# A change to a kernel

A Trainium2 kernel in raw Bass. Each change is traced through the code before it is run; then its result is given, and at the end why.

## The inputs

From the reference program:

~~~python
D_MODEL = 1024
BATCH = 1
SEQ = 128
DEPTH = 2
DEC_BATCH = 1
DEC_SEQ = 512
PAST_LEN = 128
GRID_W = 64
HEAD_DIM = 64
ROPE_BASE = 10000.0
Q_BLOCK = 128
NORM_EPS = 1e-6
NEG_INF = -1e30
DA_HEADS = 4
DA_QK = 32
DA_V = 2 * DA_QK
NA_HEADS = 4
NA_WIN_R = 8
NA_WIN_C = 16
NA_QCOLS = 16
NA_KCOLS = 2 * NA_WIN_C
SW_HEADS = 4
SW_KV_HEADS = 2
SW_WINDOW = 128
SW_BLOCK = SW_WINDOW
MLA_HEADS = 4
MLA_Q_RANK = 256
MLA_KV_RANK = 128
MLA_NOPE = 64
MLA_ROPE = 32
MLA_V = 64
N_BRANCH = 4
BRANCH_WIDTH = D_MODEL // 4
N_EXPERTS = 16
EC_CAPACITY = 2
D_EXPERT = 1024
IN_SIZES = (
    DA_HEADS * 2 * DA_QK, DA_HEADS * 2 * DA_QK, DA_HEADS * DA_V,
    NA_HEADS * HEAD_DIM, NA_HEADS * HEAD_DIM, NA_HEADS * HEAD_DIM,
    SW_HEADS * HEAD_DIM, SW_KV_HEADS * HEAD_DIM, SW_KV_HEADS * HEAD_DIM,
    MLA_Q_RANK, MLA_KV_RANK, MLA_ROPE,
)
IN_DIM = sum(IN_SIZES)
kernel_name = "hybrid_diffusion_prefix_step"
~~~

The reference program's inputs, by name, type and shape:

~~~text
x_prompt: float32 [1, 128, 1024]
x_sample: float32 [1, 512, 1024]
cache_diff_k: float32 [1, 2, 128, 4, 64]
cache_diff_v: float32 [1, 2, 128, 4, 64]
cache_na_k: float32 [1, 2, 128, 4, 64]
cache_na_v: float32 [1, 2, 128, 4, 64]
cache_swa_k: float32 [1, 2, 128, 2, 64]
cache_swa_v: float32 [1, 2, 128, 2, 64]
cache_mla_ckv: float32 [1, 2, 128, 128]
cache_mla_kpe: float32 [1, 2, 128, 32]
c: float32 [1, 1024]
c_ctx: float32 [1024]
w_mod: float32 [2, 1024, 6144]
b_mod: float32 [2, 6144]
g_norm1: float32 [2, 1024]
g_norm2: float32 [2, 1024]
w_in: float32 [2, 1024, 2464]
da_lambda: float32 [2, 4, 32]
da_subln: float32 [2, 64]
na_rpb: float32 [2, 4, 15, 31]
sw_sink: float32 [2, 4]
mla_q_norm: float32 [2, 256]
mla_w_uq: float32 [2, 256, 384]
mla_kv_norm: float32 [2, 128]
mla_w_ukv: float32 [2, 128, 512]
w_gate: float32 [2, 1024, 4096]
w_branch: float32 [2, 4, 256, 1024]
w_out: float32 [2, 1024, 1024]
w_router: float32 [2, 1024, 16]
w_e_gate: float32 [2, 16, 1024, 1024]
w_e_up: float32 [2, 16, 1024, 1024]
w_e_down: float32 [2, 16, 1024, 1024]
g_final: float32 [1024]
~~~

## The kernel

This version passes the check below. Parts that the changes do not touch are left out, as marked.

~~~python
import math
from contextlib import ExitStack
import numpy as np
import concourse.bass as bass
from concourse import mybir
F32 = mybir.dt.float32
F32R = mybir.dt.float32r
U32 = mybir.dt.uint32
ALU = mybir.AluOpType
ACT = mybir.ActivationFunctionType
AX = mybir.AxisListType
D, L, P = 1024, 2, 128
NS, NP = 512, 128
T = (NS + NP) // P
TS = NS // P
KD = D // P
GRID_W, HEADS, HD, DQK = 64, 4, 64, 32
NOPE, ROPE_D = 64, 32
DM_ = NOPE + ROPE_D
QR, KVR = 256, 128
NE, DE, CAP_S, CAP_P = 16, 1024, 64, 16
CAP = CAP_S + CAP_P
EPS = 1e-6
IN_DIM = 2464
AQ, AK, AV, BQ, BK, BV, CQ, CK, CV, DCQ, DCKV, DKPE = (
    0, 256, 512, 768, 1024, 1280, 1536, 1792, 1920, 2048, 2304, 2432)
DRQ = DKPE - NOPE
NEG = -1e30
LAM_INIT = [0.8 - 0.6 * math.exp(-0.3 * l) for l in range(L)]
NW = 512
KC = 2
NQ = KD // KC
RING = 8
HIGH = 4
WIN_N = [512, 512, 512, 512, IN_DIM - 2048]
N_MOD = 6 * D // NW
NG_IN, NG_GATE = 5, 8
CH_MOD = NQ * N_MOD * L
CH_IN, CH_GATE = NQ * NG_IN, (NQ + 1) * NG_GATE
CH_DENSE = CH_IN + CH_GATE + 2 * NQ
CH_EXP = 6 * NQ
CH_GATE0 = 2 * NQ
LOOPED = NE // 2 - 1
CH_LAYER = CH_DENSE + NE * CH_EXP
N_CHUNKS = CH_MOD + L * CH_LAYER
SIG = 6
O_COL = {"A": AQ, "B": BQ, "C": CQ, "D": DCQ}
O_BLOCKS = [AQ, AQ + 128, BQ, BQ + 128, CQ, CQ + 128, DCQ, DCQ + 128]
BLOCKS = [("D", 0), ("D", 1), ("D", 2), ("D", 3), ("A", 0), ("B", 0), ("A", 1), ("B", 1), ("C", 0), ("C", 1)]
# ... lines 50 to 72 left out
UNITS, N_PASS = plan_units()
N_UNIT = len(UNITS)
UNIT_OF = {p: i for i, u in enumerate(UNITS) for p in u["passes"]}
FIRST_UNIT = {bi: min(i for i, u in enumerate(UNITS) if u["bi"] == bi) for bi in range(len(BLOCKS))}
LAST_UNIT = {bi: max(i for i, u in enumerate(UNITS) if u["bi"] == bi) for bi in range(len(BLOCKS))}
SCALE = {"A": DQK ** -0.5, "B": HD ** -0.5, "C": HD ** -0.5, "D": DM_ ** -0.5}
PREP_AT = {}
for _bi in range(1, len(BLOCKS)):
    for _g in range(4):
        PREP_AT.setdefault(FIRST_UNIT[_bi - 1] + 1 + _g, []).append((_bi, _g))
A_UNITS = [i for i, u in enumerate(UNITS) if u["br"] == "A"]
B_UNITS = [i for i, u in enumerate(UNITS) if u["br"] == "B"]
N_C = sum(1 for u in UNITS if u["br"] == "C")
C_BEFORE = [sum(1 for u in UNITS[:i] if u["br"] == "C") for i in range(N_UNIT + 1)]
ADDS = [sum(1 for r in range(q) if r // T % 4) for q in range(8 * T + 1)]
A_BEFORE = [sum(1 for a in A_UNITS if a < i) for i in range(N_UNIT + 1)]
TAIL_BEFORE = [sum(1 for u in UNITS[:i] if len(u["kb"]) > 4) for i in range(N_UNIT + 1)]
def segments(u):
    out, col = [], 0
    runs = [(0, 1)] if u["kb"][0] == 0 else []
    rest = [k for k in u["kb"] if k]
    runs.append((rest[0], len(rest)))
    for k0, n in runs:
        a, w = k0 * P, n * P
        while w:
            s = min(w, NW - col % NW)
            out.append((col, a, s))
            col, a, w = col + s, a + s, w - s
    return out
def chunk_no(l, c):
    return CH_MOD + l * CH_LAYER + c
def width_of(g):
    c = (g - CH_MOD) % CH_LAYER
    return WIN_N[-1] if CH_MOD <= g < N_CHUNKS and CH_IN - NQ <= c < CH_IN else NW
def by_pool(g):
    l, c = divmod(g - CH_MOD, CH_LAYER)
    return g >= CH_MOD and g % 4 == 3 and (c >= CH_DENSE or (c < HIGH and l > 0))
LOW_POOL = [sum(map(by_pool, range(g + 1))) for g in range(N_CHUNKS + HIGH)]
LOW_DVE = [g + 1 - LOW_POOL[g] for g in range(N_CHUNKS + HIGH)]
def hybrid_step(nc, x_prompt, x_sample, cache_diff_k, cache_diff_v, cache_na_k, cache_na_v, cache_swa_k,
                cache_swa_v, cache_mla_ckv, cache_mla_kpe, c, c_ctx, w_mod, b_mod, g_norm1, g_norm2, w_in,
                da_lambda, da_subln, na_rpb, sw_sink, mla_q_norm, mla_w_uq, mla_kv_norm, mla_w_ukv, w_gate,
                w_branch, w_out, w_router, w_e_gate, w_e_up, w_e_down, g_final,
                k_ident, k_rope, k_mask_na, k_mask_sw,
                y_prompt, y_sample, new_diff_k, new_diff_v, new_na_k, new_na_v, new_swa_k, new_swa_v,
                new_mla_ckv, new_mla_kpe):
    ctx = ExitStack()
    with ctx:
        def sb(name, shape, dt=F32):
            return ctx.enter_context(nc.sbuf_tensor(name, shape, dt))
        def sem(name):
            return ctx.enter_context(nc.semaphore(name))
        x_dram = nc.dram_tensor("x_resid", (T * P, D), F32, kind="Internal").ap()
        xn_dram = nc.dram_tensor("x_normed", (T * P, D), F32, kind="Internal").ap()
        mod_dram = nc.dram_tensor("mod_rows", (L, 2, 6 * D), F32, kind="Internal").ap()
        rpb_dram = nc.dram_tensor("rpb_padded", (L, HEADS * 15, 127), F32, kind="Internal").ap()
        def over(name, shape, base, first):
            return nc.alloc_sbuf_tensor_at(name, shape, F32R, offset=(base + 31) // 32 * 32 + 4 * first)
        ring_at = nc.sbuf_base
        ring = sb("ring", [P, RING, KC, NW])
        low = over("low", [P, RING, KC, NW], ring_at, 0)
        high = sb("high", [P, HIGH, KC, NW], F32R)
        hT = [sb("hT_high", [P, KD, T * P], F32R), sb("hT_low", [P, KD, T * P], F32R)]
        WORK_N = T * IN_DIM
        work_at = nc.sbuf_base
        work = sb("work", [P, WORK_N])
        ATT_N = 2 * KD * T * P
        att_at = nc.sbuf_base
        att = sb("att", [P, ATT_N])
        u = work[:, :].rearrange("p (m n) -> p m n", m=T)
        merged = work[:, 0:T * D].rearrange("p (m n) -> p m n", m=T)
# ... lines 144 to 216 left out
        ps = [ctx.enter_context(nc.psum_tensor(f"bank{i}", [P, 1024], F32)) for i in range(4)]
        def bank(i, a=0, b=NW):
            return ps[i // 2][:, NW * (i % 2) + a:NW * (i % 2) + b]
        const_in = sem("const_in")
        ring_full = [sem(f"ring_full{i}") for i in range(RING)]
        ring_used = sem("ring_used")
        high_done, low_dve, low_pool = sem("high_done"), sem("low_dve"), sem("low_pool")
# ... lines 224 to 269 left out
        N_CONST = 6 + 2 * L
        N_SMALL = 18
        N_KV = 8
        BUF = 2
        def tok_in(l, m):
            if l == 0:
                return x_sample[0, m * P:(m + 1) * P, :] if m < TS else x_prompt[0]
            return x_dram[m * P:(m + 1) * P, :]
        def xn_of(q):
            return xn_att if q % 2 and q < 2 * L else xn_work
        def xn_store(l, m):
            return 16 * ((3 if m % 2 == 0 else 2) * l + m // 2 + 1)
        def w_chunk(w, n0, width, kq):
            return w.rearrange("(k p) n -> p k n", p=P)[:, kq * KC:(kq + 1) * KC, n0:n0 + width]
        def three(out, lhs, rhs_high, rhs_low, start, stop):
            nc.tensor.matmul(out, lhs[0], rhs_high, start=start, stop=False)
            nc.tensor.matmul(out, lhs[0], rhs_low, start=False, stop=False)
            return nc.tensor.matmul(out, lhs[1], rhs_high, start=False, stop=stop)
        def u_counts(l, g):
            return 13 * l + g // 2 + 1, 12 * l + (g + 1) // 2
        def k_src(br, b, kb):
            if br == "A":
                return c_ka[:, 128 * b:128 * b + 128] if kb == 0 else u[:, kb - 1, AK + 128 * b:AK + 128 * b + 128]
            if br == "B":
                return c_kb[:, 128 * b:128 * b + 128] if kb == 0 else u[:, kb - 1, BK + 128 * b:BK + 128 * b + 128]
            return c_kc[:, :] if kb == 0 else u[:, kb - 1, CK:CK + 128]
        def v_src(un, kb):
            h = un["head"]
            if un["br"] == "D":
                return vmla[:, kb, 64 * h:64 * h + 64]
            if un["br"] == "C":
                h = h // 2
            cv, off = {"A": (c_va, AV), "B": (c_vb, BV), "C": (c_vc, CV)}[un["br"]]
            return cv[:, 64 * h:64 * h + 64] if kb == 0 else u[:, kb - 1, off + 64 * h:off + 64 * h + 64]
        def gain_col(l, w, k, m):
            a = ((l * 2 + w) * KD + k) * 2 + (1 if m < TS else 0)
            return amod[:, a:a + 1]
        def shift_col(l, w, k, m):
            a = ((l * 6 + 3 * w) * KD + k) * 2 + (1 if m < TS else 0)
            return modcol[:, a:a + 1]
        block = ctx.enter_context(nc.Block())
        @block.sync
        def _(sp):
            sp.dma_start(ident[:, :], k_ident).then_inc(const_in, 16)
            with nc.allow_non_contiguous_dma("columns of small vectors"):
                sp.dma_start(cT[:, 0, :], c_ctx.rearrange("(k p) -> p k", p=P)).then_inc(const_in, 16)
                sp.dma_start(cT[:, 1, :], c[0].rearrange("(k p) -> p k", p=P)).then_inc(const_in, 16)
                for w, g in ((0, g_norm1), (1, g_norm2)):
                    for l in range(L):
                        sp.dma_start(gn_col[:, 2 * l + w, :], g[l].rearrange("(k p) -> p k", p=P)).then_inc(const_in, 16)
            sp.dma_start(rope[:, :, :], k_rope.rearrange("(m p) n -> p m n", p=P)).then_inc(const_in, 16)
            sp.dma_start(mask_na[:, :], k_mask_na).then_inc(const_in, 16)
            sp.dma_start(mask_sw[:, :, :], k_mask_sw).then_inc(const_in, 16)
            def fill(slot, src, used, width=NW):
                if used is not None:
                    sp.wait_ge(ring_used, used)
                sp.dma_start(ring[:, slot, :, 0:width], src).then_inc(ring_full[slot], 16)
            for l in range(L):
                w3 = w_mod[l].rearrange("(k p) n -> p k n", p=P)
# ... lines 329 to 335 left out
            for l in range(L):
                if l:
                    sp.wait_ge(ot_tr, 2 * T * l)
                    sp.wait_ge(lg_full, l)
                    sp.wait_ge(on_ready, T * l)
                row = lambda a: a.rearrange("(a n) -> a n", a=1)
                small = [
# ... lines 343 to 352 left out
                for dst, src in small:
                    sp.dma_start(dst, src).then_inc(small_in, 16)
                if l:
                    sp.wait_ge(xe_tr, 2 * NE * (l - 1) + 2)
                for dst, src in [
                    (c_ka, cache_diff_k[0, l].rearrange("t h n -> t (h n)")),
# ... lines 359 to 363 left out
                    (c_ckv, cache_mla_ckv[0, l]),
                    (c_kpe[:, 0:64], cache_mla_ckv[0, l][:, 0:64]),
                    (c_kpe[:, 64:96], cache_mla_kpe[0, l]),
                ]:
                    sp.dma_start(dst, src).then_inc(small_in, 16)
                n = 0
                def cache_out():
                    sp.wait_ge(u_act, 13 * (l + 1))
                    sp.wait_ge(u_dve, 12 * (l + 1))
                    sp.wait_ge(cn_ready, T * (l + 1))
                    for dst, src in [(new_mla_ckv[0, l], u[:, T - 1, DCKV:DCKV + KVR]), (new_mla_kpe[0, l], u[:, T - 1, DKPE:DKPE + ROPE_D])] + [
                            (dst[0, l].rearrange("t h n -> t (h n)"), u[:, T - 1, c0:c0 + h * 64])
                            for dst, c0, h in ((new_diff_k, AK, HEADS), (new_diff_v, AV, HEADS), (new_na_k, BK, HEADS),
                                               (new_na_v, BV, HEADS), (new_swa_k, CK, 2), (new_swa_v, CV, 2))]:
                        sp.dma_start(dst, src).then_inc(kv_out, 16)
                def dense(w, n0, width=NW, chunks=NQ):
                    nonlocal n
                    for kq in range(chunks):
                        if n == CH_IN + RING:
                            cache_out()
                        g = chunk_no(l, n)
                        fill(g % RING, w_chunk(w, n0, width, kq), g - RING + 1, width)
                        n += 1
                for j in range(NG_IN):
                    dense(w_in[l], j * NW, WIN_N[j])
                for j in range(NG_GATE):
                    half, br = j // 4, j % 4
                    dense(w_gate[l], br * D + half * NW)
                    dense(w_branch[l, br], half * NW, chunks=1)
                for j in range(2):
                    dense(w_out[l], j * NW)
                g0 = chunk_no(l, CH_DENSE)
                def matrix(w, n, g, i):
                    for k in range(KD):
                        slot = (g + k) % RING
                        src = w[l].rearrange("e (k p) n -> p e k n", p=P)[:, bass.ds(n, 1), k:k + 1, :]
                        sp.wait_ge(ring_used, i * (2 * CH_EXP) + (g + k - RING + 1))
                        sp.dma_start(ring[:, slot, :, :].rearrange("p h n -> p (h n)"),
                                     src.rearrange("p e k n -> p (e k n)")).then_inc(ring_full[slot], 16)
                def expert(e, i, last=False):
                    g = g0 + CH_GATE0 + e * CH_EXP
                    matrix(w_e_up, i * 2 + e, g, i)
                    if not last:
                        matrix(w_e_gate, i * 2 + (e + 1), g + 2 * NQ, i)
                    matrix(w_e_down, i * 2 + e, g + (2 if last else 4) * NQ, i)
                matrix(w_e_gate, 0, g0, 0)
                with sp.Fori(0, LOOPED) as i:
                    expert(0, i)
                    expert(1, i)
                expert(0, LOOPED)
                expert(1, LOOPED, last=True)
            for j in range(HIGH):
                g = N_CHUNKS + j
                fill(g % RING, w_chunk(w_e_down[L - 1, NE - 1], 0, NW, j), g - RING + 1)
        @block.tensor
        def _(pe):
            mm, tr = nc.tensor.matmul, nc.tensor.transpose
            def split_done(g, i=None):
                s, n = (low_pool, LOW_POOL[g]) if by_pool(g) else (low_dve, LOW_DVE[g])
                if i is None:
                    pe.wait_ge(s, n)
                else:
                    pe.wait_ge(s, i * (2 * CH_EXP // 4 * (1 if by_pool(g) else 3)) + n)
            def turn4(dst, src, done):
                for k in range(4):
                    ins = tr(dst(k), src(k), ident[:, :])
                ins.then_inc(done, 1)
            pe.wait_ge(const_in, 16 * N_CONST)
            pe.wait_ge(cs_ready, 4)
            pe.sem_inc(mod_tr, BUF - 1)
            def cols(j, row):
                pe.wait_ge(mod_row, row + BUF)
                pe.wait_ge(mod_col, row + (BUF - 1))
                pe.sem_inc(pe_held, 1)
                for b in range(4):
                    ins = tr(bank(2 + j, 2 * b, 2 * b + 2), modrow[:, j, b * P:(b + 1) * P], ident[0:2, 0:2])
                ins.then_inc(mod_tr, 1)
            for l in range(L):
                with pe.Fori(0, N_MOD // 2) as i:
                    def rows(j):
                        for kq in range(NQ):
                            c = NQ * j + kq
                            pe.wait_ge(low_dve, i * (2 * NQ) + (l * NQ * N_MOD + c + 1))
                            for k in range(KC):
                                kk = kq * KC + k
                                ins = three(bank(j)[0:2, :], [t[:, kk, :] for t in csT], high[:, c % HIGH, k, :], low[:, c % RING, k, :],
                                            kk == 0, kk == KD - 1)
                            ins.then_inc(ring_used, 1)
                    for j in range(2):
                        rows(j)
# ... lines 454 to 456 left out
            for l in range(L):
                q1, q2 = 2 * l, 2 * l + 1
                def norm_turn(q, m, banks):
                    t = T * q + m
                    pe.wait_ge(xn_ready, t + 1)
                    if m >= 2:
                        pe.wait_ge(norm_low, 2 * (t - 1))
                    for half in range(2):
                        b = banks + 2 * (m % 2) + half
                        turn4(lambda k: bank(b, k * P, (k + 1) * P),
                              lambda k: xn_of(q)[:, m % 2, (4 * half + k) * P:(4 * half + k + 1) * P], norm_tr)
# ... lines 468 to 470 left out
                def w_in_part(n, m, kq):
                    q, g = T * n + m, chunk_no(l, NQ * n + kq)
                    for k in range(KC):
                        kk = kq * KC + k
                        ins = three(bank(q % 8, 0, WIN_N[n]), [t[:, kk, m * P:(m + 1) * P] for t in hT],
                                    high[:, g % HIGH, k, 0:WIN_N[n]], low[:, g % RING, k, 0:WIN_N[n]], kk == 0, kk == KD - 1)
                    if kq == NQ - 1 and m < T - 1:
                        ins.then_inc(u_full, 1)
                    if m == T - 1:
                        ins.then_inc(ring_used, 1)
                norm_turn(q1, 0, 4)
                for m in range(T):
# ... lines 483 to 551 left out
                def scores(ui):
                    un = UNITS[ui]
                    if ui == FIRST_UNIT[un["bi"]]:
                        pe.wait_ge(prep_ev, 4 * len(BLOCKS) * l + 4 * (un["bi"] + 1))
                    for (r0, rn), p in zip(un["rows"], un["passes"]):
                        if p >= 2:
                            pe.wait_ge(p_ready, N_PASS * l + p - 1)
                        b = un["bi"] % 2
                        for col, a, w in segments(un):
                            ins = mm(ps[p % 2][:, col:col + w], qT[r0:r0 + rn, b, un["m"] * P:(un["m"] + 1) * P],
                                     kT[r0:r0 + rn, b, a:a + w], start=True, stop=True)
                        ins.then_inc(s_full, 1)
                def turn(ui):
                    un = UNITS[ui]
                    if un["br"] == "A":
                        pe.wait_ge(w_ready, len(A_UNITS) * l + A_BEFORE[ui] + 1)
                    else:
                        pe.wait_ge(p_ready, N_PASS * l + un["passes"][0] + 1)
                    if ui:
                        pe.wait_ge(t_act, N_UNIT * l + ui)
                        pe.wait_ge(t_dve, TAIL_BEFORE[N_UNIT] * l + TAIL_BEFORE[ui])
                    for i in range(len(un["kb"])):
                        ins = tr(ps[2][:, i * P:(i + 1) * P], prob[:, un["passes"][0] % 4, i * P:(i + 1) * P], ident[:, :])
                    ins.then_inc(t_full, 1)
                def values(ui):
                    un = UNITS[ui]
                    pe.wait_ge(t_act, N_UNIT * l + ui + 1)
                    pe.wait_ge(t_dve, TAIL_BEFORE[N_UNIT] * l + TAIL_BEFORE[ui + 1])
                    if ui:
                        pe.wait_ge(o_ev, N_UNIT * l + ui)
                    for i, kb in enumerate(un["kb"]):
                        ins = mm(bank(6, 0, HD), probT[:, ui % 2, i * P:(i + 1) * P], v_src(un, kb),
                                 start=(i == 0), stop=(i == len(un["kb"]) - 1))
                    ins.then_inc(o_full, 1)
# ... lines 586 to 605 left out
                for j in range(NG_GATE):
                    for kq in range(NQ + 1):
                        g = chunk_no(l, CH_IN + (NQ + 1) * j + kq)
                        split_done(g)
                        for m in range(T):
# ... lines 611 to 625 left out
                            if m < T - 1 and kq == NQ:
                                ins.then_inc(b_full, 1)
                        ins.then_inc(ring_used, 1)
                pe.wait_ge(g_mul, NG_GATE * T * (l + 1))
                for m in range(T):
# ... lines 631 to 636 left out
                def w_out_part(half, m, kq):
                    g = chunk_no(l, CH_DENSE - 2 * NQ + NQ * half + kq)
                    for k in range(KC):
                        kk = kq * KC + k
                        ins = three(bank((T * half + m) % 8), [t[:, kk, m * P:(m + 1) * P] for t in mergedT],
                                    high[:, g % HIGH, k, :], low[:, g % RING, k, :], kk == 0, kk == KD - 1)
                    if kq == NQ - 1 and m < T - 1:
                        ins.then_inc(wo_full, 1)
                    if m == T - 1:
                        ins.then_inc(ring_used, 1)
                for kq in range(NQ):
                    split_done(chunk_no(l, CH_DENSE - 2 * NQ + kq))
# ... lines 649 to 679 left out
                def rows_turn(b, fills):
                    pe.wait_ge(xe_in[b], fills)
                    for half in range(2):
                        for k in range(4):
                            kk = 4 * half + k
                            ins = tr(bank(6 + half, k * CAP, (k + 1) * CAP), xe[0:CAP, b, kk * P:(kk + 1) * P], ident[0:CAP, 0:CAP])
                        ins.then_inc(xe_tr, 1)
# ... lines 687 to 689 left out
                def matrix(g, i, first, stat, before=()):
                    for k in range(KD):
                        for at, step in before:
                            if at == k:
                                step()
                        split_done(g + k, i)
                        for half in range(2):
                            ins = three(bank(first + half)[0:CAP, :], stat(k), high[:, (g + k) % HIGH, half, :],
                                        low[:, (g + k) % RING, half, :], k == 0, k == KD - 1)
                        ins.then_inc(ring_used, 1)
                def expert(e, i, last=False):
                    g = g0 + CH_GATE0 + e * CH_EXP
                    n_exp = i * 2 + (NE * l + e)
                    def turn_next():
                        rows_turn(1 - e, i * 16 + 16 * (NE // 2 * l + (1 if e == 0 else 2)))
                    def turn_hid():
                        for half in range(2):
                            pe.wait_ge(hid_ready, n_exp * 2 + (half + 1 + BUF))
                            for k in range(4):
                                kk = 4 * half + k
                                ins = tr(bank(6 + half, k * CAP, (k + 1) * CAP), hid[0:CAP, kk * P:(kk + 1) * P], ident[0:CAP, 0:CAP])
                            ins.then_inc(hid_tr, 1)
                    def silu_read(half):
                        return lambda: pe.wait_ge(silu_ready, n_exp * 2 + (half + 1))
                    def hid_in(half):
                        return lambda: pe.wait_ge(hidT_low, n_exp * 2 + (half + 1))
                    rows_of = lambda b: lambda kk: [t[:, b, kk, :] for t in xeT]
                    matrix(g, i, 2, rows_of(e), [] if last else [(2, turn_next)])
                    if not last:
                        pe.wait_ge(xe_ready, n_exp * 2 + 4)
                        matrix(g + 2 * NQ, i, 0, rows_of(1 - e), [(0, silu_read(1)), (NQ, turn_hid)])
                    else:
                        turn_hid()
                    pe.wait_ge(y_ready, n_exp + 1)
                    matrix(g + (2 if last else 4) * NQ, i, 4, lambda kk: [t[:, kk, :] for t in hidT], [(0, hid_in(0)), (4, hid_in(1))])
                pe.wait_ge(xe_ready, 2 * NE * l + 2)
                matrix(g0, 0, 0, lambda kk: [t[:, 0, kk, :] for t in xeT])
                with pe.Fori(0, LOOPED) as i:
                    expert(0, i)
                    expert(1, i)
                expert(0, LOOPED)
                expert(1, LOOPED, last=True)
        @block.scalar
        def _(act):
            A = nc.scalar.activation
            def split_high(g, i=None):
                if i is None:
                    act.wait_ge(ring_full[g % RING], 16 * (g // RING + 1))
                    if g >= HIGH:
                        act.wait_ge(ring_used, g - HIGH + 1)
                else:
                    act.wait_ge(ring_full[g % RING], i * (16 * 2 * CH_EXP // RING) + 16 * (g // RING + 1))
                    act.wait_ge(ring_used, i * (2 * CH_EXP) + (g - HIGH + 1))
                w = width_of(g)
                A(high[:, g % HIGH, :, 0:w], ring[:, g % RING, :, 0:w], ACT.Copy).then_inc(high_done, 1)
            def high_part(dst, src, done):
                return A(dst, src.rearrange("p (k n) -> p k n", k=4), ACT.Copy).then_inc(done, 1)
            act.wait_ge(const_in, 16 * N_CONST)
            for b in range(2):
                act.sem_inc(mod_out[b], 16)
            for g in range(2):
                A(csf[:, :, g], cT[:, g, :], ACT.Silu).then_inc(cs_ready, 1)
            act.wait_ge(cs_ready, 2)
            A(csT[0][:, :, :], csf[:, :, :], ACT.Copy).then_inc(cs_ready, 1)
            for g in range(HIGH):
                split_high(g)
            for l in range(L):
                with act.Fori(0, N_MOD // 2) as i:
                    for j in range(2):
                        act.wait_ge(mod_row, i * 2 + (l * N_MOD + j - 1 + BUF))
                        act.dma_start(bm[:, j, :], b_mod[l:l + 1, bass.ds((i * 2 + j) * NW, NW)].broadcast_to([2, NW])).then_inc(bm_full[j], 16)
                        for kq in range(NQ):
                            g = l * NQ * N_MOD + NQ * j + kq + HIGH
                            act.wait_ge(ring_full[g % RING], i * 16 + 16 * (g // RING + 1))
                            act.wait_ge(ring_used, i * (2 * NQ) + (g - HIGH + 1))
                            A(high[:, g % HIGH, :, :], ring[:, g % RING, :, :], ACT.Copy).then_inc(high_done, 1)
                        act.wait_ge(mod_row, i * 2 + (l * N_MOD + j + 1 + BUF))
                        act.dma_start(mod_dram[l][:, bass.ds((i * 2 + j) * NW, NW)], modrow[:, j, :]).then_inc(mod_out[j], 16)
            act.wait_ge(amod_ready, 2 * L)
            for l in range(L):
                q1, q2 = 2 * l, 2 * l + 1
                def std(q, m):
                    t = T * q + m
                    act.wait_ge(var_ready, t + 1)
                    A(sd[:, m:m + 1], var[:, m:m + 1], ACT.Sqrt).then_inc(sd_ready, 1)
                def modulate(q, m, banks):
                    t = T * q + m
                    for half in range(2):
                        act.wait_ge(norm_tr, 2 * t + half + 1)
                        b = banks + 2 * (m % 2) + half
                        for k in range(4):
                            kk = 4 * half + k
                            ins = A(bank(b, k * P, (k + 1) * P), bank(b, k * P, (k + 1) * P), ACT.Identity,
                                    bias=shift_col(l, q % 2, kk, m), scale=gain_col(l, q % 2, kk, m))
                        ins.then_inc(mod_done, 1)
                        act.wait_ge(mod_done, 2 * t + half + 1)
                        high_part(hT[0][:, 4 * half:4 * half + 4, m * P:(m + 1) * P], bank(b), norm_high)
# ... lines 787 to 791 left out
                for n in range(NG_IN):
                    for kq in range(NQ):
                        g = chunk_no(l, NQ * n + kq)
                        if kq == NQ - 1:
                            for m in range(T):
                                q = T * n + m
                                if q % 2 == 0:
                                    if m < T - 1:
                                        act.wait_ge(u_full, (T - 1) * (NG_IN * l + n) + m + 1)
                                    else:
                                        act.wait_ge(ring_used, g + 1)
                                    A(u[:, m, n * NW:n * NW + WIN_N[n]], bank(q % 8, 0, WIN_N[n]), ACT.Copy).then_inc(u_act, 1)
                        split_high(g + HIGH)
# ... lines 805 to 868 left out
                for j in range(NG_GATE):
                    for kq in range(NQ + 1):
                        g = chunk_no(l, CH_IN + (NQ + 1) * j + kq)
                        if kq == NQ - 1:
                            for m in range(T):
# ... lines 874 to 876 left out
                                else:
                                    act.wait_ge(ring_used, g + 1)
                                if q >= SIG:
                                    act.wait_ge(g_mul, NG_GATE * T * l + q - SIG + 1)
# ... lines 881 to 899 left out
                def rows_high(b, mods):
                    for half in range(2):
                        act.wait_ge(xe_mod, mods + (half + 1))
                        high_part(xeT[0][:, b, 4 * half:4 * half + 4, :], bank(6 + half, 0, 4 * CAP), xe_high)
                def silu(half, n, used):
                    act.wait_ge(ring_used, used)
                    act.wait_ge(hid_ready, n * 2 + BUF)
                    A(sil[0:CAP, half, :], bank(half)[0:CAP, :], ACT.Silu).then_inc(silu_ready, 1)
                def expert(e, i, last=False):
                    n_exp = i * 2 + (NE * l + e)
                    for j in range((4 if last else 6) * NQ):
                        g = g0 + CH_GATE0 + e * CH_EXP + j
                        if j == 4 and not last:
                            rows_high(1 - e, n_exp * 2 + 2)
                        if j == 4 * NQ and not last:
                            for half in range(2):
                                silu(half, n_exp + 1, i * (2 * CH_EXP) + g)
                        if j == (2 * NQ if last else 3 * NQ + 1):
                            for half in range(2):
                                act.wait_ge(hid_tr, n_exp * 2 + (half + 1))
                                high_part(hidT[0][:, 4 * half:4 * half + 4, :], bank(6 + half, 0, 4 * CAP), hidT_high)
                        split_high(g + HIGH, i)
# ... lines 922 to 935 left out
        def _(dve):
            V = nc.vector
            steps = [0]
            def then(ins):
                steps[0] += 1
                ins.then_inc(dve_step, 1)
                dve.wait_ge(dve_step, steps[0])
            def split_low(g):
                if by_pool(g):
                    return
                dve.wait_ge(high_done, g + 1)
                w = width_of(g)
                V.tensor_tensor(low[:, g % RING, :, 0:w], ring[:, g % RING, :, 0:w], high[:, g % HIGH, :, 0:w].bitcast(F32),
                                ALU.subtract).then_inc(low_dve, 1)
            def low_part(dst, src, top, done):
                V.tensor_tensor(dst, src.rearrange("p (k n) -> p k n", k=4), top.bitcast(F32), ALU.subtract).then_inc(done, 1)
            def backwards(ap):
                dims = [list(d) for d in ap.ap]
                step, n = dims[-1]
                return bass.AP(ap.tensor, ap.offset + step * (n - 1), dims[:-1] + [[-step, n]])
            def rope_tile(X, cos, sin, tmp, heads, q):
                t = tmp.rearrange("p (h a j q) -> p h a j q", h=heads, a=2, j=2)
                for j in range(2):
                    s = sin.rearrange("p (o a j q) -> p o a j q", o=1, a=2, j=2)[:, :, :, j, :].broadcast_to([P, heads, 2, q])
                    then(V.tensor_tensor(t[:, :, :, j, :], X[:, :, :, 1 - j, :], s, ALU.mult))
                flat = X.rearrange("p h a j q -> p h (a j q)")
                cc = cos.rearrange("p (o n) -> p o n", o=1).broadcast_to([P, heads, 4 * q])
                then(V.tensor_tensor(flat, flat, cc, ALU.mult))
                return V.tensor_tensor(flat, flat, tmp.rearrange("p (h n) -> p h n", h=heads), ALU.add)
# ... lines 965 to 975 left out
            for l in range(L):
                with dve.Fori(0, N_MOD // 2) as i:
                    for j in range(2):
                        q0 = l * N_MOD + j
                        for kq in range(NQ):
                            g = l * NQ * N_MOD + NQ * j + kq + HIGH
                            dve.wait_ge(high_done, i * (2 * NQ) + (g + 1))
                            V.tensor_tensor(low[:, g % RING, :, :], ring[:, g % RING, :, :], high[:, g % HIGH, :, :].bitcast(F32),
                                            ALU.subtract).then_inc(low_dve, 1)
                        dve.wait_ge(ring_used, i * (2 * NQ) + (NQ * q0 + NQ))
                        dve.wait_ge(bm_full[j], i * 16 + 16 * (l * (N_MOD // 2) + 1))
                        dve.wait_ge(mod_tr, i * 2 + (q0 - 1 + BUF))
                        dve.wait_ge(mod_out[j], i * 16 + 16 * (l * (N_MOD // 2) + 1))
                        V.tensor_tensor(modrow[:, j, :], bank(j)[0:2, :], bm[:, j, :], ALU.add).then_inc(mod_row, 1)
                        dve.wait_ge(mod_tr, i * 2 + (q0 + BUF))
                        V.tensor_copy(modcol_all[:, bass.ds(i * 16 + q0 * 8, 8)], bank(3 - j, 0, 8)).then_inc(mod_col, 1)
            dve.wait_ge(mod_tr, L * N_MOD + BUF)
            V.tensor_copy(modcol[:, (L * N_MOD - 1) * 8:L * N_MOD * 8], bank(3, 0, 8)).then_inc(mod_col, 1)
# ... lines 994 to 1003 left out
            def stats(q, m, last=False):
# ... lines 1005 to 1018 left out
                else:
                    V.tensor_scalar(xn_of(q)[:, m % 2, :], xt[:, m, :], rstd[:, m:m + 1], None, ALU.mult).then_inc(xn_ready, 1)
            def norm_lows(q, m, banks):
                t = T * q + m
                for half in range(2):
                    ks = slice(4 * half, 4 * half + 4)
                    dve.wait_ge(norm_high, 2 * t + half + 1)
                    low_part(hT[1][:, ks, m * P:(m + 1) * P], bank(banks + 2 * (m % 2) + half), hT[0][:, ks, m * P:(m + 1) * P], norm_low)
            for l in range(L):
# ... lines 1028 to 1034 left out
                for n in range(NG_IN):
                    for kq in range(NQ):
                        g = chunk_no(l, NQ * n + kq)
                        if kq == NQ - 1:
                            for m in range(T):
                                q = T * n + m
                                if q % 2:
                                    if m < T - 1:
                                        dve.wait_ge(u_full, (T - 1) * (NG_IN * l + n) + m + 1)
                                    else:
                                        dve.wait_ge(ring_used, g + 1)
                                    V.tensor_copy(u[:, m, n * NW:n * NW + WIN_N[n]], bank(q % 8, 0, WIN_N[n])).then_inc(u_dve, 1)
                        split_low(g + HIGH)
# ... lines 1048 to 1056 left out
                for m in range(TS):
                    X = u[:, m, DKPE:DKPE + 32].rearrange("p (h a j q) -> p h a j q", h=1, a=2, j=2)
# ... lines 1059 to 1071 left out
                if l:
                    dve.wait_ge(pad_out, 16 * l)
                V.tensor_scalar(rpad[:, 48:79], backwards(rraw[:, :]), 1.0 / SCALE["B"], None, ALU.mult).then_inc(pad_ready, 1)
                for m in range(T):
                    dve.wait_ge(qm_full, T * l + m + 1)
# ... lines 1077 to 1080 left out
                    if m == T - 1:
                        V.tensor_copy(dst, src).then_inc(qm_ready, 1)
                        continue
                    then(V.tensor_copy(dst, src))
                    X = dst.rearrange("p (h n) -> p h n", h=HEADS)[:, :, NOPE:DM_].rearrange("p h (a j q) -> p h a j q", a=2, j=2)
# ... lines 1086 to 1090 left out
                def combine(v):
                    w = len(UNITS[v]["kb"]) * P
                    p1, p2 = UNITS[v]["passes"]
                    dve.wait_ge(p_ready, N_PASS * l + p2 + 1)
                    then(V.reciprocal(cmap[:, v % 4:v % 4 + 1], sm[:, p2 % 8:p2 % 8 + 1]))
                    then(V.scalar_tensor_tensor(out=cmap[:, v % 4:v % 4 + 1], in0=cmap[:, v % 4:v % 4 + 1], scalar=neglam,
                                                in1=sm[:, p1 % 8:p1 % 8 + 1], op0=ALU.mult, op1=ALU.mult))
                    V.scalar_tensor_tensor(out=prob[:, p1 % 4, 0:w], in0=prob[:, p2 % 4, 0:w], scalar=cmap[:, v % 4:v % 4 + 1],
                                           in1=prob[:, p1 % 4, 0:w], op0=ALU.mult, op1=ALU.add).then_inc(w_ready, 1)
                for ui in range(N_UNIT + 2):
                    if ui < N_UNIT:
# ... lines 1102 to 1109 left out
                        for p in un["passes"]:
# ... lines 1111 to 1113 left out
                            S = ps[p % 2]
# ... lines 1115 to 1128 left out
                            else:
                                V.tensor_scalar(negm[:, c8:c8 + 1], mx[:, c8:c8 + 1], -SCALE[br], None, ALU.mult).then_inc(s_max, 1)
                    if 1 <= ui <= N_UNIT:
                        v = ui - 1
# ... lines 1133 to 1141 left out
                    if ui >= 2:
# ... lines 1143 to 1151 left out
                        col = O_COL[un["br"]] + HD * un["head"]
                        V.tensor_scalar(u[:, un["m"], col:col + HD], bank(6, 0, HD), rinv[:, r:r + 1], None, ALU.mult).then_inc(o_ev, 1)
                dve.wait_ge(o_ev, N_UNIT * (l + 1))
                for m in range(T):
# ... lines 1156 to 1171 left out
                for j in range(NG_GATE):
                    half, br = divmod(j, 4)
                    for kq in range(NQ + 1):
                        g = chunk_no(l, CH_IN + (NQ + 1) * j + kq)
                        if kq == NQ:
                            for m in range(T):
# ... lines 1178 to 1181 left out
                                else:
                                    dve.wait_ge(ring_used, g + 1)
                                if br == 0:
                                    dst = merged[:, m, half * NW:(half + 1) * NW]
# ... lines 1186 to 1198 left out
                def residual(half, m, g):
                    cols = slice(half * NW, (half + 1) * NW)
                    if m < T - 1:
                        dve.wait_ge(wo_full, (T - 1) * (2 * l + half) + m + 1)
                    else:
                        dve.wait_ge(ring_used, g + 1)
                    dve.wait_ge(x_in[m], 16 * (q2 + 1))
                    then(V.tensor_tensor(sq[:, 0:NW], bank((T * half + m) % 8), gate1_b[:, 1 if m < TS else 0, cols], ALU.mult))
                    return V.tensor_tensor(xt[:, m, cols], xt[:, m, cols], sq[:, 0:NW], ALU.add)
# ... lines 1208 to 1246 left out
                then(V.tensor_copy(top_f[:, 0:CAP_S], top_i[:, 0:CAP_S]))
                V.tensor_scalar(top_f[:, CAP_S:CAP], top_i[:, CAP_S:CAP], float(NS), None, ALU.add).then_inc(top_ready, 1)
                dve.wait_ge(topT_tr, l + 1)
                then(V.tensor_copy(gateT[:, 0:NE], bank(3, 0, NE)[0:CAP, :]))
# ... lines 1251 to 1254 left out
                def exp_then(ins, count):
                    ins.then_inc(exp_step, 1)
                    dve.wait_ge(exp_step, count)
# ... lines 1258 to 1263 left out
                            def wide(t, o):
                                return t[:, o:o + 2 * KD].rearrange("p (k g) -> p k g", g=2)[:, ks, g:g + 1].broadcast_to([P, 4, c1 - c0])
# ... lines 1266 to 1272 left out
                def rows_low(b, highs):
                    for half in range(2):
                        ks = slice(4 * half, 4 * half + 4)
                        dve.wait_ge(xe_high, highs + (half + 1))
                        low_part(xeT[1][:, b, ks, :], bank(6 + half, 0, 4 * CAP), xeT[0][:, b, ks, :], xe_ready)
                def y_half(half, e, used):
                    dve.wait_ge(ring_used, used)
                    return V.scalar_tensor_tensor(out=ybuf[0:CAP, e, half * NW:(half + 1) * NW], in0=bank(4 + half)[0:CAP, :],
                                                  scalar=gate_c[:, e:e + 1], in1=gate2_b[0:CAP, half * NW:(half + 1) * NW],
                                                  op0=ALU.mult, op1=ALU.mult)
                g0 = chunk_no(l, CH_DENSE)
                def expert(e, i, last=False, gather=True):
                    n_exp = i * 2 + (NE * l + e)
                    down = (2 if last else 4) * NQ
                    for j in range(down + 2 * NQ):
                        g = g0 + CH_GATE0 + e * CH_EXP + j
                        if j == 3 and not last:
                            rows_mod(1 - e, n_exp * 2 + 2, n_exp * 2 + 2)
                        if j == 5 and not last:
                            rows_low(1 - e, n_exp * 2 + 2)
                        if j == 2 * NQ:
                            dve.wait_ge(ring_used, i * (2 * CH_EXP) + g)
                            for half in range(2):
                                dve.wait_ge(silu_ready, n_exp * 2 + (half + 1))
                                V.tensor_tensor(hid[0:CAP, half * NW:(half + 1) * NW], sil[0:CAP, half, :], bank(2 + half)[0:CAP, :], ALU.mult).then_inc(hid_ready, 1)
                        if j == 6 and gather:
                            V.tensor_copy(idx_g[:, e, 0:1], idxT[:, bass.ds(i * 2 + (e + 2), 1)]).then_inc(idx_ready, 1)
                        if j == 2 * NQ + 1:
                            dve.wait_ge(added, n_exp + (BUF - 1))
                            V.tensor_copy(gate_c[:, e:e + 1], gateT[:, bass.ds(i * 2 + e, 1)])
                            V.tensor_copy(idx_s[:, e, 0:1], idxT[:, bass.ds(i * 2 + e, 1)]).then_inc(gate_set, 1)
                        if j == (2 * NQ if last else 3 * NQ + 2):
                            for half in range(2):
                                ks = slice(4 * half, 4 * half + 4)
                                dve.wait_ge(hidT_high, n_exp * 2 + (half + 1))
                                low_part(hidT[1][:, ks, :], bank(6 + half, 0, 4 * CAP), hidT[0][:, ks, :], hidT_low)
                        if not by_pool(g + HIGH):
                            dve.wait_ge(high_done, i * (2 * CH_EXP) + (g + HIGH + 1))
                            V.tensor_tensor(low[:, (g + HIGH) % RING, :, :], ring[:, (g + HIGH) % RING, :, :],
                                            high[:, g % HIGH, :, :].bitcast(F32), ALU.subtract).then_inc(low_dve, 1)
                    dve.wait_ge(gate_set, n_exp + 1)
                    y_half(0, e, i * (2 * CH_EXP) + (g + 1))
                    y_half(1, e, i * (2 * CH_EXP) + (g + 1)).then_inc(y_ready, 1)
                rows_mod(0, 2 * NE * l, 2 * NE * l)
                rows_low(0, 2 * NE * l)
# ... lines 1318 to 1329 left out
        def _(pool):
            G = nc.gpsimd
            steps = [0]
            def then(ins):
                steps[0] += 1
                ins.then_inc(pool_step, 1)
                pool.wait_ge(pool_step, steps[0])
            def rope_tile(X, cos, sin, tmp, heads, q):
                t = tmp.rearrange("p (h a j q) -> p h a j q", h=heads, a=2, j=2)
                for j in range(2):
                    s = sin.rearrange("p (o a j q) -> p o a j q", o=1, a=2, j=2)[:, :, :, j, :].broadcast_to([P, heads, 2, q])
                    then(G.tensor_tensor(t[:, :, :, j, :], X[:, :, :, 1 - j, :], s, ALU.mult))
                flat = X.rearrange("p h a j q -> p h (a j q)")
                cc = cos.rearrange("p (o n) -> p o n", o=1).broadcast_to([P, heads, 4 * q])
                then(G.tensor_tensor(flat, flat, cc, ALU.mult))
                return G.tensor_tensor(flat, flat, tmp.rearrange("p (h n) -> p h n", h=heads), ALU.add)
# ... lines 1346 to 1349 left out
            for l in range(L):
# ... lines 1351 to 1356 left out
                for m in range(TS):
# ... lines 1358 to 1360 left out
                    for c0, heads, d4, t0 in ((AQ, 16, 8, 0), (CQ, 6, 16, 64)):
                        w = heads * 4 * d4
                        X = u[:, m, c0:c0 + w].rearrange("p (h a j q) -> p h a j q", h=heads, a=2, j=2)
# ... lines 1364 to 1371 left out
                for b in range(2):
# ... lines 1373 to 1375 left out
                    for h in range(2):
                        for r in range(2):
                            off = ((l * HEADS + 2 * b + h) * 15 + 1 - r) * 127
                            src = bass.AP(rpb_dram.tensor, off, [[1, GRID_W], [127, 14], [1, GRID_W]])
                            pool.dma_start(na_tab[64 * r:64 * r + 64, h, :].rearrange("p (j n) -> p j n", n=GRID_W), src).then_inc(natab_in, 16)
                n = 0
                for q in range(NG_GATE * T):
# ... lines 1383 to 1407 left out
                def gather(b, ready):
                    pool.wait_ge(idx_ready, ready)
                    pool.sem_inc(pool_held, 1)
                    pool.indirect_dma_start(out=xe[0:CAP, b, :], out_offset=None, in_=xn_dram,
                                            in_offset=bass.IndirectOffsetOnAxis(ap=idx_g[:, b, 0:1], axis=0)).then_inc(xe_in[b], 16)
                def split_low(g, i=None):
                    n = g + 1 if i is None else i * (2 * CH_EXP) + (g + 1)
                    pool.wait_ge(high_done, n)
                    G.tensor_tensor(low[:, g % RING, :, :], ring[:, g % RING, :, :], high[:, g % HIGH, :, :].bitcast(F32),
                                    ALU.subtract).then_inc(low_pool, 1)
                g0 = chunk_no(l, CH_DENSE) + HIGH - 1
                def expert(e, i, last=False, rows=True):
                    n_exp = i * 2 + (NE * l + e)
                    at = CH_GATE0 + e * CH_EXP
                    for j in range(2 * HIGH + HIGH, (4 if last else 6) * NQ + 1, HIGH):
                        split_low(g0 + at + j, i)
                        if j == 4 * HIGH and rows:
                            gather(e, i * 2 + (NE * l + e + 3))
                    pool.wait_ge(y_ready, n_exp + 2)
                    pool.sem_inc(pool_held, 1)
                    pool.indirect_dma_start(out=x_dram, out_offset=bass.IndirectOffsetOnAxis(ap=idx_s[:, e, 0:1], axis=0),
                                            in_=ybuf[0:CAP, e, :], in_offset=None, compute_op=ALU.add).then_inc(y_out, 16)
                    if not last:
                        for j in range(HIGH, 2 * HIGH + 1, HIGH):
                            split_low(g0 + at + CH_EXP + j, i)
                    pool.wait_ge(y_out, n_exp * 16 + 16)
                    pool.sem_inc(added, 1)
# ... lines 1435 to 1458 left out
_INS = ["x_prompt", "x_sample", "cache_diff_k", "cache_diff_v", "cache_na_k", "cache_na_v", "cache_swa_k",
# ... lines 1460 to 1462 left out
_OUTS = [(1, NP, D), (1, NS, D), (1, L, NP, 4, 64), (1, L, NP, 4, 64), (1, L, NP, 4, 64), (1, L, NP, 4, 64),
# ... lines 1464 to 1482 left out
    return np.eye(P, dtype=np.float32), rope, np.ascontiguousarray(np.concatenate([na, na], axis=0)[:, ::-1]), sw
def kernel(**inputs):
# ... lines 1485 to 1490 left out
    for name, a in given:
        arrays[f"in_{name}"] = a
        args.append(nc.dram_tensor(f"in_{name}", a.shape, mybir.dt.from_np(a.dtype), kind="ExternalInput").ap())
    for i, shape in enumerate(_OUTS):
        args.append(nc.dram_tensor(f"out_{i}", shape, F32, kind="ExternalOutput").ap())
# ... lines 1496 to 1499 left out
~~~

## The check

Each version is built for the chip and then run in the instruction-level simulator with its race detector on. The run must end, and the outputs must be finite and agree with the reference within bounds. A version can fail by a data race, a semaphore race, a deadlock, NaN or inf, wrong values, a read of memory that it has not written, or a refusal by the build. The simulator fills memory that was never written with NaN and refuses most reads of bytes that still belong to an earlier tile. The race detector takes semaphore waits and drains, with what follows from them, as order. Queue order serves between TensorE's matmuls and transposes, except in the row-tile case below; on another engine it does not order a compute instruction's write after an earlier compute instruction's read, whatever the distance. It also counts as data races, when nothing orders them, two engines on one PSUM bank and 32-partition quadrant, reads included; two matmuls from different row tiles of one tiling mode into one bank and quadrant; and two Pool instructions in which different Q7 cores both read or both write the same 16 partitions, the cores being counted from each operand's start partition. A wait on an engine's compute instruction covers its earlier compute instructions. Most reads of SBUF or PSUM bytes last written under another tensor's name are refused, padding included.

## Change 1, to the kernel above

~~~diff
--- before.py
+++ after.py
@@ -107,6 +107,17 @@
 def by_pool(g):
     l, c = divmod(g - CH_MOD, CH_LAYER)
     return g >= CH_MOD and g % 4 == 3 and (c >= CH_DENSE or (c < HIGH and l > 0))
+def fill_slot(g):
+    in_pairs = CH_MOD <= g < N_CHUNKS and (g - CH_MOD) % CH_LAYER >= CH_DENSE
+    return g % RING // 2 * 2 if in_pairs else g % RING
+def count_fills():
+    out, of_slot = [], [0] * RING
+    for g in range(N_CHUNKS + HIGH):
+        if fill_slot(g) == g % RING:
+            of_slot[g % RING] += 1
+        out.append(of_slot[fill_slot(g)])
+    return out
+FILLS = count_fills()
 LOW_POOL = [sum(map(by_pool, range(g + 1))) for g in range(N_CHUNKS + HIGH)]
 LOW_DVE = [g + 1 - LOW_POOL[g] for g in range(N_CHUNKS + HIGH)]
 def hybrid_step(nc, x_prompt, x_sample, cache_diff_k, cache_diff_v, cache_na_k, cache_na_v, cache_swa_k,
@@ -394,12 +405,12 @@
                     dense(w_out[l], j * NW)
                 g0 = chunk_no(l, CH_DENSE)
                 def matrix(w, n, g, i):
-                    for k in range(KD):
+                    for k in range(0, KD, 2):
                         slot = (g + k) % RING
-                        src = w[l].rearrange("e (k p) n -> p e k n", p=P)[:, bass.ds(n, 1), k:k + 1, :]
-                        sp.wait_ge(ring_used, i * (2 * CH_EXP) + (g + k - RING + 1))
-                        sp.dma_start(ring[:, slot, :, :].rearrange("p h n -> p (h n)"),
-                                     src.rearrange("p e k n -> p (e k n)")).then_inc(ring_full[slot], 16)
+                        src = w[l].rearrange("e (k p) n -> p e k n", p=P)[:, bass.ds(n, 1), k:k + 2, :]
+                        sp.wait_ge(ring_used, i * (2 * CH_EXP) + (g + k + 2 - RING))
+                        sp.dma_start(ring[:, slot:slot + 2, :, :].rearrange("p s h n -> p s (h n)"),
+                                     src.rearrange("p e k n -> p (e k) n")).then_inc(ring_full[slot], 16)
                 def expert(e, i, last=False):
                     g = g0 + CH_GATE0 + e * CH_EXP
                     matrix(w_e_up, i * 2 + e, g, i)
@@ -733,12 +744,13 @@
         def _(act):
             A = nc.scalar.activation
             def split_high(g, i=None):
+                slot = fill_slot(g)
                 if i is None:
-                    act.wait_ge(ring_full[g % RING], 16 * (g // RING + 1))
+                    act.wait_ge(ring_full[slot], 16 * FILLS[g])
                     if g >= HIGH:
                         act.wait_ge(ring_used, g - HIGH + 1)
                 else:
-                    act.wait_ge(ring_full[g % RING], i * (16 * 2 * CH_EXP // RING) + 16 * (g // RING + 1))
+                    act.wait_ge(ring_full[slot], i * (16 * 2 * CH_EXP // RING) + 16 * FILLS[g])
                     act.wait_ge(ring_used, i * (2 * CH_EXP) + (g - HIGH + 1))
                 w = width_of(g)
                 A(high[:, g % HIGH, :, 0:w], ring[:, g % RING, :, 0:w], ACT.Copy).then_inc(high_done, 1)
~~~

### Trace

1. The hunks in order.
 - Module level: `fill_slot`, `count_fills` and `FILLS`. They alter which `ring_full` semaphore covers a chunk, and to what count.
 - SP `matrix`: one DMA now fills two ring slots and increments only `ring_full[slot]` of the even one; its `ring_used` bound changes.
 - ACT `split_high`: the `ring_full` wait uses `fill_slot(g)` and `FILLS[g]`, in both the static and the `i` form.

2. Constants. NQ = 4 and N_MOD = 12, so CH_MOD = 96. CH_IN = 20, CH_GATE = 40, CH_DENSE = 68, CH_EXP = 24, CH_LAYER = 68 + 384 = 452, N_CHUNKS = 1000. Expert chunks start at g0 = 164 (slot 4) in layer 0 and 616 (slot 0) in layer 1. Layer 1 starts at chunk 548.

3. Do the pairs stay inside the ring? In `matrix`, g is g0, g0+8+24e, or those plus multiples of 8, hence always even. For g = 164 and k = 0, 2, 4, 6 the slots are 4, 6, 0, 2, so `slot:slot+2` ends at 8 at most. The even start holds for 616 too.

4. Operands of the DMA. The destination is [P, 2, 1024]: `p s (h n)` keeps the partitions in dim 0. The source is [P, 1, 2, 1024] folded to [P, 2, 1024]; the `e` dim has size 1, so folding it with `k` adds no stride. Row k goes to slot+k as 1024 values, the layout that `high[:, ..., half, :]` already consumes as halves. SP needs no cast. k:k+2 stops at 8 = KD.

5. Is a slot overwritten too early? The pair holds chunks g+k and g+k+1. The later one replaces chunk g+k+1-8, which is free at `ring_used` >= g+k-6. The wait is `g + k + 2 - RING`, the same number. For 164 and 165 it is 158, chunk 157 used. PE increments after the product that follows both halves' splits, so this covers ACT, DVE and Pool reads of the slot as well.

6. Can the tighter bound deadlock? Splitting chunk X needs `ring_used` >= X-3. Filling an even X needs only X-6. The fill bound is met earlier than the split bound, so no cycle arises here.

7. Counts on entry to the experts. An even slot is filled once in every eight chunks in both regions, so FILLS[g] for even g equals g//8+1. For 164: 21, wait 336 on `ring_full[4]`. Chunk 165 gives `fill_slot` = 4 and FILLS = 21 without a new count: the same DMA covers both. For odd slots, slot 5 has dense fills at 5, 13, ..., 157, which is 20, and none during layer 0's experts. The arithmetic in `count_fills` agrees.

8. The loop form. Forty-eight chunks per trip put 6 fills on each even slot, 96 increments, and `i * (16 * 2 * CH_EXP // RING)` is 96. At i = 0, chunk 212 gives FILLS 27 and 432. At i = 3 the real chunk is 356: 288 + 432 = 720 = 16*45, and 356//8+1 = 45. A middle trip is right.

9. What of the last trip, where the static g and the real chunk may fall in different regions? In ACT `expert`, `split_high(g + HIGH, i)` looks four chunks ahead. With e = 1 and `last`, j runs to 15, so the static argument reaches g0 + 8 + 24 + 15 + 4 = g0 + 51, i.e. 212 to 215 for the last four. With i = LOOPED = 7 the real chunks are 336 higher: 548 to 551. These are layer 1's first w_in chunks, c = 0 to 3. ACT's own calls of `expert` are among the lines left out, but SP and PE print `expert(1, LOOPED, last=True)`. ACT's layer loop starts at `split_high(g + HIGH)` with g = `chunk_no(l, 0)`, so chunks 548 to 551 must come from this look-ahead.

10. Who fills 548 to 551? SP's `dense` calls `fill(g % RING, ...)`, one DMA per chunk, each with `.then_inc(ring_full[slot], 16)`: slots 4, 5, 6, 7 on four different semaphores. ACT evaluates `fill_slot` on the static 213, which satisfies `in_pairs`, and gets slot 4.
 - Real 548: wait `ring_full[4]` >= 672 + 432 = 1104 = 16*69, met by 548's own fill. Right.
 - Real 549: again `ring_full[4]` >= 1104. Its data comes by another DMA, which increments `ring_full[5]` from 320 to 336. Nothing waits for that.
 - Real 550: `ring_full[6]`, right. Real 551: `ring_full[6]` again, while its fill signals `ring_full[7]`.

11. Does another wait order ACT's read of slot 5 after that DMA? The second wait is `ring_used` >= 7*48 + 213 - 3 = 546, PE's progress on older chunks, which does not depend on the fill of 549. DVE and Pool wait on `high_done`, downstream of ACT. The next wait on `ring_full[5]` is for chunk 557, later. Both fills are issued from SP in order, yet the Trainium skill's DMA page says completion is not FIFO per issuing engine and that only the full increment means landed data. So `A(high[:, g % HIGH, ...], ring[:, g % RING, ...])` reads slot 5 while 549's DMA may be writing it. No edge exists on any schedule.

12. The same recurs at the end of layer 1. SP's closing `fill` for 1000 to 1003 uses slots 0 to 3 singly, and ACT with static g in the pair region waits on slots 0, 0, 2, 2. Chunks 1001 and 1003 are read unordered. That comes later than 549.

13. Weighing. The pair DMA, its reuse bound and the steady loop counts close. The fault is the look-ahead past the paired region, where the slot is picked from the static number: a DMA write and an ACT read of ring slots 5 and 7 that nothing orders, certain for a detector that takes only waits and drains, with what follows from them, as order. Stale weights could also give wrong values, but only if the DMA lands late. The counts waited for are reached, so a hang is not expected. The forecast is a data race at the change from layer 0 to layer 1.

Verdict before the run: it fails with a data race (chance of passing: 4 in 100).

### Result

The version failed with a data race.

~~~text
RaceCondition: Single-core race (core 0)
READ(ring) without proper synchronization with prior op WRITE(ring) that updates ring_full5 to 336, but this READ only waited on ring_full5 >= 320. The prior op is SDMA packets on HWDGE queue of SP (qSPDynamicHW) engines 0,1,2,3,4,5,6,7,8,9,10,11,12,13,14,15 (#411 on engine 0).
Prior Instruction I-632 :  SP DMACopy wait:S[ring_used]>=542 out=[dt.float32@ring_set+5120:[[8192, 128], [512, 2], [1, 512]]] in=[dt.float32@in_w_in_set+3153920:[[2464, 128], [315392, 2], [1, 512]]] queue=qSPDynamicHW mode=Copy oob_is_err=True cce_op=AluOpType.bypass single_packet=False ant_dge_precooked=True  update:S[ring_full5]+=16
Current Instruction I-13360 : ACT Activation wait:S[ring_used]>=546 out=[dt.float32r@high_set+1024:[[4096, 128], [1, 1024]]] in=[dt.float32@ring_set+5120:[[8192, 128], [1, 1024]], 0, 1, 0] func=ActivationFunctionType.Copy  update:S[high_done]++1
~~~

## Trying a fix

Steps 10 and 11 found it: I-632 is chunk 549's fill, raising `ring_full5` to 336, and I-13360 is its copy, waiting only `ring_used` >= 546. `split_high` needs the real chunk number in `last`, which also cures chunks 551, 1001 and 1003 of step 12.

~~~diff
--- before.py
+++ after.py
@@ -931,5 +931,8 @@
                                 act.wait_ge(hid_tr, n_exp * 2 + (half + 1))
                                 high_part(hidT[0][:, 4 * half:4 * half + 4, :], bank(6 + half, 0, 4 * CAP), hidT_high)
-                        split_high(g + HIGH, i)
+                        if last:
+                            split_high(g + HIGH + LOOPED * 2 * CH_EXP)
+                        else:
+                            split_high(g + HIGH, i)
                 rows_high(0, 2 * NE * l)
                 for j in range(CH_GATE0):
~~~

Adding 336 gives chunk 549 its own wait, `ring_full[5]` >= 16 * 21 = 336; chunk 1001 likewise gets slot 1. Ring and high slots stay, since 336 divides by 8 and 4, and the `ring_used` bound is still 546. Earlier calls stay inside the paired region. The left-out call of `expert` likely passes `LOOPED` with `last`, as SP and PE do. The remaining risk is a fault that the race hid in layer 1. Chance of passing: 91 in 100.

The patched version passed the check.

The run confirms the patch, on no chip. It cures the fault, keeps the pair DMA and makes chunks 549, 551, 1001 and 1003 wait for their own slots' semaphores. "waiting only `ring_used` >= 546" tells what I-13360 itself carries; the wait for `ring_full[4]` >= 1104 stands before it on ACT and does not cover chunk 549's DMA. `LOOPED` in the patch rests on a left-out ACT call, inferred from SP and PE. `split_high` could convert the number instead where `i` is a Python integer.

## Why change 1 failed

By the Trainium skill's DMA page, only the full increment means that all of a DMA's data has landed; here ACT had waited for the fill of chunk 548, issued before that of chunk 549, and for no count that shows chunk 549's landed. Before the change each chunk signalled its own slot's semaphore with the uniform count `g // RING + 1`, so static number plus trip offset stayed exact across the region's end. On a chip ACT may split old weights if the fill lands late.

The trace in hindsight. The forecast was right. Steps 9 to 11 decided it. Step 9 rested on ACT's left-out calls of `expert`, inferred from SP, PE and the first look-ahead of the layer loop; the result bears that inference out. The failing run stopped before step 12's second place, chunks 1001 and 1003 at the end of layer 1. The patched version does not have it: the real number is at least `N_CHUNKS`, so `fill_slot` returns `g % RING`, and its run reached the end without a race.

To carry over. When a change makes the choice of semaphore depend on the region that a chunk lies in, check each prefetch that runs past the region's end inside a loop body reused with a trip offset: the semaphore and the count must come out as they do for the real chunk number, which the first trip's number need not give.
